# A change to a kernel

A Trainium2 kernel in raw Bass. Each change is traced through the code before it is run; then its result is given, and at the end why.

## The inputs

From the reference program:

~~~python
D_MODEL = 1024
BATCH = 1
SEQ = 1024
DEPTH = 2
CHUNK = 64
N_MIXERS = 2
EPS = 1e-6
RET_HEADS = 4
RET_QK_DIM = D_MODEL // RET_HEADS
RET_V_DIM = 2 * D_MODEL // RET_HEADS
RET_QK_WIDTH = RET_HEADS * RET_QK_DIM
RET_WIDTH = RET_HEADS * RET_V_DIM
ROPE_BASE = 10000.0
ATT_HEADS = 16
ATT_HEAD_DIM = 2 * D_MODEL // ATT_HEADS
ATT_WIDTH = ATT_HEADS * ATT_HEAD_DIM
LEFT_CHUNKS = 8
BAND = (LEFT_CHUNKS + 1) * CHUNK
MAX_REL = 2 * CHUNK
N_RET_LAYERS = (DEPTH + 1) // 2
N_ATT_LAYERS = DEPTH // 2
DEPTH_2 = 1
POOL_WINDOWS = (2, 4, 8, 16)
POOL_WIDTH = D_MODEL // 2
POOL_GROUP = POOL_WIDTH // len(POOL_WINDOWS)
N_HEADS = 8
QK_NOPE = 64
QK_ROPE = 32
QK_HEAD = QK_NOPE + QK_ROPE
V_HEAD = 64
ATTN_WIDTH = N_HEADS * V_HEAD
Q_LORA = D_MODEL // 4
KV_LORA = D_MODEL // 8
MIX_WIDTH = POOL_WIDTH + ATTN_WIDTH
IN_SPLITS = (POOL_WIDTH, POOL_WIDTH, Q_LORA, KV_LORA, QK_ROPE, ATTN_WIDTH)
IN_WIDTH = sum(IN_SPLITS)
ROPE_THETA = 10000.0
Q_BLOCK = 128
def setup_inputs(seed=0):
    out = dict(first_inputs(seed))
    for name, value in second_inputs(seed + 1).items():
        if name != "x":
            out[name + "_2"] = value
    return out
def setup_inputs(seed=0):
    import zlib
    import numpy as np
    out = dict(_drawn_inputs(seed))
    spreads = {}
    factors = {'att_q_g': 8.0,
     'att_k_g': 8.0,
     'att_rel_bias': 2.772,
     'ada_b_2': 6.256,
     'norm_g_2': 6.959,
     'pool_scale_2': 8.0,
     'g_q_lat_2': 8.0,
     'w_uq_2': 5.587,
     'g_kv_lat_2': 8.0,
     'g_qnorm_2': 8.0,
     'g_knorm_2': 8.0}
    for name, (base, spread) in spreads.items():
        noise = np.random.default_rng([zlib.crc32(name.encode()), seed]).standard_normal(out[name].shape)
        drawn = base * np.exp(spread * noise) if base else spread * noise
        out[name] = __import__('jax').numpy.asarray(drawn.astype(out[name].dtype))
    for name, factor in factors.items():
        out[name] = (out[name] * factor).astype(out[name].dtype)
    return out
~~~

## The kernel

This version passes the check below. Parts that the changes do not touch are left out, as marked.

~~~python
from contextlib import ExitStack
import math
import numpy as np
import concourse.bass as bass
from concourse import mybir
F32 = mybir.dt.float32
F32R = mybir.dt.float32r
I32 = mybir.dt.int32
ALU = mybir.AluOpType
ACT = mybir.ActivationFunctionType
AX = mybir.AxisListType
P = 128
D = 1024
S = 1024
NT = S // P
# ... lines 16 to 30 left out
LH, LQK, LNOPE, LROPE, LV = 8, 96, 64, 32, 64
QLAT, KVLAT = 256, 128
LATW = QLAT + KVLAT + LROPE
HR = LROPE // 2
# ... lines 35 to 96 left out
def build_program(nc, t):
    with ExitStack() as ctx:
# ... lines 99 to 122 left out
        def place(name, at, shape, dt=F32):
            size = 4 * int(np.prod(shape[1:]))
            assert at * 1024 + size <= ARENA * 1024, (name, at, size)
            with ExitStack() as own:
                if at:
                    own.enter_context(nc.sbuf_tensor(f"below_{name}", [P, int(at * 256)], F32))
                return own.enter_context(nc.sbuf_tensor(name, shape, dt))
# ... lines 130 to 143 left out
        ang = place("ang", 186, [P, S])
        turns = place("turns", 190, [P, S])
        ada_c = place("ada_c", 164, [P, ADA, 512])
        acc = place("acc", 182, [P, 512])
        m_rowbuf = place("m_rowbuf", 184, [P, 512])
        u_sq = place("u_sq", 196, [P, 1024])
        gate = place("gate", 196, [P, D])
        o_tmp = place("o_tmp", 200, [P, 2, 512])
        cos = place("cos", 196, [P, S])
        sin = place("sin", 200, [P, S])
        r_q = [place(f"r_q{n}", at, [P, 2, S]) for n, at in enumerate((164, 96))]
        r_k = [place(f"r_k{n}", at, [P, 2, S]) for n, at in enumerate((172, 104))]
        r_v = [place(f"r_v{n}", 32 + 16 * n, [P, NT, 512]) for n in range(2)]
        r_g = [place(f"r_g{a}", 64 * a, [P, RH, 4, 512]) for a in range(2)]
        r_olo = [place(f"r_olo{a}", 64 * a, [P, RH, 4, 512], F32R) for a in range(2)]
        r_ohi = [place(f"r_ohi{a}", (32, 96)[a], [P, RH, 4, 512], F32R) for a in range(2)]
        r_s = place("r_s", 112, [P, 2, S])
        r_tmp = place("r_tmp", 180, [P, 2, S])
        r_decay = [place(f"r_decay{n}", at, [P, NT * P]) for n, at in enumerate((188, 120))]
        r_junk = place("r_junk", 124, [P, 512])
        a_at = (164, 96, 108, 52)
        a_q = [place(f"a_q{n}", at, [P, NT, P]) for n, at in enumerate(a_at)]
        a_k = [place(f"a_k{n}", at + 4, [P, NT, P]) for n, at in enumerate(a_at)]
        a_v = [place(f"a_v{n}", at + 8, [P, NT, P]) for n, at in enumerate(a_at)]
        a_g = [place(f"a_g{a}", 64 * a, [P, AH, 512]) for a in range(2)]
        a_olo = [place(f"a_olo{a}", 64 * a, [P, AH, 512], F32R) for a in range(2)]
        a_ohi = [place(f"a_ohi{a}", (32, 96)[a], [P, AH, 512], F32R) for a in range(2)]
        a_p = place("a_p", 176, [P, 3, BANDW])
        a_pT = place("a_pT", 184, [P, 2, BANDW])
        a_bias = place("a_bias", 189, [P, 2, BANDW])
        l_lat = place("l_lat", 164, [P, NT, LATW])
        l_u = place("l_u", 177, [P, 4, PADW])
        l_sum = place("l_sum", 193.25, [P, 2, PADW])
        l_pw = place("l_pw", 201.5, [P, 4, P])
        l_edge = place("l_edge", 203.5, [P, 4, 2, 8])
        l_e8 = place("l_e8", 203.75, [P, 2, 8])
        cos2 = place("cos2", 0, [P, NT, HR])
        sin2 = place("sin2", 0.5, [P, NT, HR])
        l_fr = place("l_fr", 1, [P, 3, NT, HR])
        l_qlhi = place("l_qlhi", 96, [P, 2, S], F32R)
        l_qllo = place("l_qllo", 104, [P, 2, S], F32R)
        l_klhi = place("l_klhi", 4, [P, S], F32R)
        l_kllo = place("l_kllo", 8, [P, S], F32R)
# ... lines 187 to 193 stand in the diff
        l_o = [place(f"l_o{a}", 64 + 16 * a, [P, KD, 512]) for a in range(2)]
        l_olo = [place(f"l_olo{a}", 64 + 16 * a, [P, KD, 512], F32R) for a in range(2)]
        l_ohi = [place(f"l_ohi{a}", 96 + 16 * a, [P, KD, 512], F32R) for a in range(2)]
        l_t = [[[place(f"l_t{n}{k}{low}", 96 + 16 * n + 8 * k + 4 * low, [P, NT, P], F32R) for low in range(2)]
                for k in range(2)] for n in range(2)]
        l_p = place("l_p", 48, [P, 3, S])
        l_pT = [[[place(f"l_pT{low}{n}{c}", at, [P, 4, 2 * P], F32R) for c, at in enumerate(row)]
                 for n, row in enumerate(rows)] for low, rows in enumerate((((144, 148), (152, 156)), ((160, 60), (196, 200))))]
        l_half = place("l_half", 136 + 2 * ((OUT[2, 0] + 3) % RING), [P, 512])
        raw_mix = [place(f"raw_mix{j}", 4 * j, [P, 1024]) for j in range(4)]
        sb("arena", [P, ARENA * 256])
        ld = [sem(f"raw_in{j}") for j in range(5)]
        w_rounded, w_split, w_used = sem("w_rounded"), sem("w_split"), sem("w_used")
        sums_done = sem("sums_done")
        m1s_done = sem("m1s_done")
        ev = sem("ev")
        p_silu, p_unit = sem("p_silu"), sem("p_unit")
        u_sums, u_roots = sem("u_sums"), sem("u_roots")
        chain = sem("chain")
        stored = {c: sem(f"stored_{c}") for c in QUADS}
        const_in, pos_in, late_in = sem("const_in"), sem("pos_in"), sem("late_in")
        c_ready, dve_init = sem("c_ready"), sem("dve_init")
        ada_in = [[sem(f"ada_in{n}{c}") for c in range(3)] for n in range(4)]
        first_acc = sem("first_acc")
        cols_done, cols_ready = sem("cols_done"), sem("cols_ready")
        cols_in = sem("cols_in")
        rope_reduced, rope_tables = sem("rope_reduced"), sem("rope_tables")
        m_in, m_acc, m_red, m_row, m_st = (
            sem(n) for n in ("m_in", "m_acc", "m_red", "m_row", "m_st"))
        x_got = [sem(f"x_got{n}") for n in range(4)]
        x1_got = [sem(f"x1_got{n}") for n in range(4)]
        n_sq, n_root, n_rr, n_xn = (sem(n) for n in ("n_sq", "n_root", "n_rr", "n_xn"))
        n_turned, n_act, n_dve = sem("n_turned"), sem("n_act"), sem("n_dve")
        x_sums, x_round, x_split = sem("x_sums"), sem("x_round"), sem("x_split")
        o_round, o_split = sem("o_round"), sem("o_split")
        o_done, o_free, o_x = sem("o_done"), sem("o_free"), sem("o_x")
        gate_in = sem("gate_in")
        x_saved = [sem(f"x_saved{n}") for n in range(4)]
        rqk_in = [sem(f"rqk_in{n}") for n in range(2)]
        rv_in = [sem(f"rv_in{n}") for n in range(2)]
        rg_in = [sem(f"rg_in{n}") for n in range(RH)]
        rd_in = [sem(f"rd_in{n}") for n in range(2)]
        r_rope, r_sdone, r_sready, r_odone, r_sq, r_root, r_rinv, r_gated, r_turned, r_evac = (
# ... lines 237 to 245 left out
        (l_pads, l_sums, l_roots, l_latok, l_diff, l_ydone, l_yready, l_lturned, l_lhi, l_llo, l_rcopied,
         l_updone, l_upfree, l_sq, l_rr, l_qdone, l_kdone, l_kchain, l_sdone, l_max, l_neg, l_exp, l_rinv, l_prob,
         l_vhi, l_vfree, l_phi, l_half_ok, l_headhi, l_pdone, l_pevac, l_odone, l_gated) = (
            sem(n) for n in ("l_pads", "l_sums", "l_roots", "l_latok", "l_diff", "l_ydone", "l_yready",
                             "l_lturned", "l_lhi", "l_llo", "l_rcopied", "l_updone", "l_upfree", "l_sq", "l_rr",
                             "l_qdone", "l_kdone", "l_kchain", "l_sdone", "l_max", "l_neg", "l_exp", "l_rinv",
# ... lines 252 to 300 left out
                if ring is w_lo:
                    return up_lo[kind[1] // 2][:, kind[1] % 2]
                return (w_hi if kind[1] < 4 else w_lo)[:, n % RING]
            if kind[0] == "P":
                nw = BLOCKS[kind[1]][3]
                return ring[:, n % RING].rearrange("p (k n) -> p k n", k=2)[:, :, 0:nw]
            return ring[:, n % RING]
        def out_rows(l, pair):
            half = PAIRS[l] // 2
            c, k = divmod(2 * pair, half)
            c %= 2
            if l == 0:
                return 32 * (k // 4) + 24 + 4 * c + k % 4
            if l == 1:
                return ATT0 + 40 * (k // 4) + 32 + 4 * c + k % 4
            return MIX0 + 40 + 8 * c + k
        def o_tiles(tensors, l, a, k, b):
            if l == 0:
                return tensors[a][:, k // 4, b, (k % 4) * P:(k % 4 + 1) * P]
            return tensors[a][:, k, b * P:(b + 1) * P]
        def o_pair(tensors, l, a, kp):
            if l == 0:
                return tensors[a][:, kp // 2, :, (kp % 2) * 256:(kp % 2) * 256 + 256]
            return tensors[a][:, 2 * kp:2 * kp + 2, :]
        o_raw = {0: r_g, 1: a_g, 2: l_o}
        o_hi = {0: r_ohi, 1: a_ohi, 2: l_ohi}
        o_lo = {0: r_olo, 1: a_olo, 2: l_olo}
        O_SPLITS = {0: 0, 1: 16, 2: 32}
        def o_split_count(l, a, kp):
            return O_SPLITS[l] + a * (PAIRS[l] // 4) + kp + 1
        def head_unit(heads, h, k):
            return k if h == 0 else (NT + 2) * (h - 1) + 2 + TURN_AT[heads][k] + k + 1
        def prob_unit(heads, e):
            h, i = divmod(e, NT)
            return (NT + 2) * h + 2 + i + (sum(i > at for at in TURN_AT[heads]) if h + 1 < heads else 0)
        def a_unit(h, k):
            return head_unit(AH, h, k)
        def a_prob_unit(e):
            return prob_unit(AH, e)
        l_tables_ = l_tables[:, :].rearrange("p (s e c m n) -> p s e c m n", s=2, e=2, c=2, m=NT)
        l_square = [l_squares[:, n, 0:LH * LQK] for n in range(2)]
        qk_stats = st[:, 0:2 * NT * LH].rearrange("p (s m h) -> p s m h", s=2, m=NT)
        DVE_SCALED = 4
# ... lines 344 to 355 stand in the diff
            return 2 * ((n + 3) % 4)
        def l_head_bank(n):
            bank = 6 if n == 1 else 4
            return psf[0:LQK, bank * 512:bank * 512 + S].rearrange("p (m n) -> p m n", m=NT)
        def l_rows(h):
            return slice(LV * (h % 2), LV * (h % 2) + LV)
        def a_tile(e):
            return e // NT, ORDER[e % NT]
        block = ctx.enter_context(nc.Block())
        @block.sync
        def _(sp):
            def load_raw(j, s):
                k0, nw = (4 if j in (R21, R22) else 0), BLOCKS[s][3]
                c0 = nw if j in (R12, R22) else 0
                w0 = BLOCKS[s][0] + k0
                sp.dma_start(raw_quad(j, s), t["w"][w0:w0 + 4, :, c0:c0 + nw].rearrange("k p n -> p k n"))\
                    .then_inc(ld[j], 16)
            def load_pair(l, p):
                j, _ = raw_pair(l, p)
                w0 = out_rows(l, p)
                sp.dma_start((raw_mix if l == 2 else raw)[j][:, :].rearrange("p (k n) -> p k n", k=2),
                             t["w"][w0:w0 + 2].rearrange("k p n -> p k n")).then_inc(ld[j], 16)
            def load_up(p):
                j, w0 = (R11, R12, R22)[p], MIX0 + 32 + (4, 0, 2)[p]
                sp.dma_start(raw[j][:, :].rearrange("p (k n) -> p k n", k=2),
                             t["w"][w0:w0 + 2].rearrange("k p n -> p k n")).then_inc(ld[j], 16)
            def next_pair(l, p):
                sp.wait_ge(w_split, OUT[l, 0] + 2 * (p - 4) + 2)
                load_pair(l, p)
            def store(s, quad):
                n = SILU.index(s) if s in SILU else UNIT.index(s) if s in UNIT else None
                kind = BLOCKS[s][2]
                if kind == "silu":
                    sp.wait_ge(p_silu, 4 * n + QUADS.index(quad) + 1)
                elif kind == "unit":
                    sp.wait_ge(p_unit, 4 * n + QUADS.index(quad) + 1)
                else:
                    sp.wait_ge(ev, evicted(s, quad))
                a, c = int(quad[1]) - 1, int(quad[2]) - 1
                buf = quad_tile(quads[quad], s)
                if BLOCKS[s][1] == "F":
                    rows, columns = slice(256 * c, 256 * c + 256), slice(512 * a, 512 * a + 512)
                    src = buf
                else:
                    nw = BLOCKS[s][3]
                    rows, columns = slice(512 * a, 512 * a + 512), slice(nw * c, nw * c + nw)
                    src = quads[quad][:, 0:4 * nw].rearrange("p (b n) -> p b n", b=4)
                sp.dma_start(rows_of(s)[rows, columns].rearrange("(b p) n -> p b n", p=P), src)\
# ... lines 404 to 415 left out
            def x_load(l, a, b):
                src = t["x"] if l == 0 else t["res"]
                m = 4 * a + b
                sp.dma_start(x_in[:, b], src[m * P:(m + 1) * P, :]).then_inc(x_got[b], 16)
# ... lines 420 to 622 left out
                sp.wait_ge(a_odone, NT * AH)
                out_loads(1, FIRST_BLOCK[2] if LAST > 1 else None)
            if LAST > 1:
                def l_second():
                    in_memory(LAT)
                    sp.dma_start(l_lat[:, :, :], rows_of(LAT).rearrange("(m p) n -> p m n", p=P)).then_inc(l_latin, 16)
                def l_first():
                    in_memory(LU)
                    sp.wait_ge(n_turned, 48)
                    for n in range(4):
                        sp.dma_start(l_u[:, n, PAD:PAD + S], rows_of(LU)[n * P:(n + 1) * P, :]).then_inc(l_uin[n], 16)
                    sp.dma_start(l_pw[:, :, :], t["pool_w"]).then_inc(l_consts, 16)
                    sp.dma_start(l_edge[:, :, :, :], t["edge"]).then_inc(l_consts, 16)
                    sp.dma_start(st[:, 184:192].bitcast(I32), t["pos2"]).then_inc(l_consts, 16)
                    sp.dma_start(qk_rows[:, 0], t["g_qnorm"][LNOPE:].partition_broadcast(P)).then_inc(l_consts, 16)
                    sp.dma_start(qk_rows[:, 1], t["g_knorm"][LNOPE:].partition_broadcast(P)).then_inc(l_consts, 16)
                def l_after(i):
                    sp.wait_ge(w_used, product_end(31, i))
                    if i == 0:
                        sp.dma_start(cos2[:, :, :], t["inv2"].partition_broadcast(P)).then_inc(l_consts, 16)
                    if i == 5:
                        in_memory(LGP)
                        for a in range(2):
                            sp.dma_start(l_o[a][:, 0:4], rows_of(LGP)[:, 512 * a:512 * a + 512].rearrange(
                                "(g p) n -> p g n", p=P)).then_inc(l_gpin, 16)
                    if i == 6:
                        in_memory(LGA)
                        for a in range(2):
                            sp.dma_start(l_o[a][:, 4:8], rows_of(LGA)[:, 512 * a:512 * a + 512].rearrange(
                                "(g p) n -> p g n", p=P)).then_inc(l_gain, 16)
                projections(2, {29: l_first, 30: l_second}, l_after)
                sp.wait_ge(l_pdone, 2 * head_unit(LH, LH - 1, 0) + 2)
                for n in range(4):
                    load_pair(2, n)
                sp.wait_ge(l_odone, NT * LH // 2)
                gate_load(2)
                out_loads(2, None)
            sp.wait_ge(m_st, 16 * (14 if LAST else 9))
            for b in range(4):
                sp.wait_ge(x_saved[b], 16 * 2 * (LAST + 1))
        @block.gpsimd
        def _(pool):
            def low(n):
# ... lines 666 to 693 stand in the diff
                        pool.tensor_tensor(l_p[:, e % 3], l_p[:, e % 3],
                                           st[:, 136 + e % 4:137 + e % 4].to_broadcast([P, S]), ALU.mult)\
                            .then_inc(l_prob, 1)
                        if 57 <= e < 60:
                            low(n + e - 57)
                    pool.wait_ge(l_gated, 2 * LH)
                if LAST < 2 or not OUT[2, 0] <= n < OUT[2, 0] + 3:
                    low(n)
        @block.tensor
        def _(pe):
            def product(out, a_hi_, a_lo_, b_hi_, b_lo_, first, last):
                pe.matmul(out, a_hi_, b_hi_, start=first, stop=False, skip_group_check=True)
                pe.matmul(out, a_hi_, b_lo_, start=False, stop=False, skip_group_check=True)
                return pe.matmul(out, a_lo_, b_hi_, start=False, stop=last, skip_group_check=True)
            def turn_half(l, a, tiles):
                pe.wait_ge(n_xn, 8 * l + 4 * a + 4)
                for k in tiles:
                    if k >= 4:
                        turned_evac(pe, l, a, k - 4)
                    for b in range(4):
                        tr = pe.transpose(ps[:, 4 + k % 4, b * P:(b + 1) * P], xn[:, b, k * P:(k + 1) * P],
                                          ident[:, :])
                    tr.then_inc(n_turned, 1)
            def bank_wait(s, i):
                if i < 4 and s > 0:
                    pe.wait_ge(ev, evicted(s - 1, ("c21", "u2", "c12", "v")[i]))
                if i < 2 and s in FIRST_BLOCK[1:3]:
                    pe.wait_ge(o_free, 16 * FIRST_BLOCK.index(s) - 4)
                if i == 1 and s - 1 in ADA_BLOCKS:
                    pe.wait_ge(m_row, ADA_BLOCKS.index(s - 1) + 1)
                if i == 4:
                    pe.wait_ge(m1s_done, s + 1)
                if i > 4:
                    pe.wait_ge(ev, evicted(s, "c11" if i == 5 else "u3"))
            def block_product(l, s, i):
                v = VARIANTS[i]
                kind, nw = BLOCKS[s][1], BLOCKS[s][3]
                out = product_banks(s, i)
                bank_wait(s, i)
                for j in range(2):
                    n = PRODUCT[s, i] + j
                    pe.wait_ge(w_split, n + 1)
                    if s == FIRST_BLOCK[l]:
# ... lines 737 to 937 left out
            if LAST > 1:
                projections(2)
                pe.wait_ge(ev, evicted(31, "c21"))
                pe.wait_ge(l_latok, 2)
                for n in range(3):
                    if n == 2:
                        pe.wait_ge(ev, evicted(31, "c12"))
                    for m in range(NT):
                        c = (n + 2) % 3
                        tr = pe.transpose(psf[:, n * 1024 + m * P:][:, 0:P], l_lat[:, m, c * P:(c + 1) * P],
                                          ident[:, :])
                    tr.then_inc(l_lturned, 1)
                for n in range(4):
                    if n == 0:
                        pe.wait_ge(l_diff, 4)
                        pe.wait_ge(l_consts, 16 * 6)
                    else:
                        pe.wait_ge(l_llo, n)
                    for a in range(2):
                        pe.matmul(ps[:, y_bank(n) + a], l_pw[:, n], l_u[:, n, PAD + 512 * a:PAD + 512 * a + 512],
                                  start=True, stop=True).then_inc(l_ydone, 1)
                for u in range(2 * NT):
                    if u < 4:
                        pe.wait_ge(l_llo, max(1, u))
                        pe.wait_ge(l_yready, 2 * u + 2)
                    elif u < NT + 4:
                        pe.wait_ge(l_vfree, u - 3)
                    else:
                        pe.wait_ge(l_upfree, u - 3 - NT)
                    if u in (0, NT):
                        pe.wait_ge(w_split, UP[1 if u == 0 else 5] + 1)
                    bank, tok = up_bank(u), slice((u % NT) * P, (u % NT + 1) * P)
                    for c in range(2):
                        if u < NT:
                            n = UP[c]
                            mm = product(ps[:, bank + c], l_klhi[:, tok], l_kllo[:, tok], w_ring(w_hi, n),
                                         w_ring(w_lo, n), True, True)
                        else:
                            for k in range(2):
                                n = UP[2 + 2 * c + k]
                                mm = product(ps[:, bank + c, 0:384], l_qlhi[:, k, tok], l_qllo[:, k, tok],
                                             w_ring(w_hi, n)[:, 0:384], w_ring(w_lo, n)[:, 0:384], k == 0, k == 1)
                    if u == 2 * NT - 1:
                        mm.then_inc(w_used, 6)
# ... lines 982 to 988 stand in the diff
                    if n > 1:
                        pe.wait_ge(l_pevac, 2 * n)
                    for m in range(NT):
                        tr = pe.transpose(l_head_bank(n)[:, m], (l_k if k else l_q)[:, m, h * LQK:(h + 1) * LQK],
                                          ident[:, :])
                    tr.then_inc(l_pdone, 2)
                def l_scores(e):
                    h, i = divmod(e, NT)
                    if i == 0:
                        pe.wait_ge(l_pevac, 2 * head_unit(LH, h, 1) + 2)
                    if e >= 2:
                        pe.wait_ge(l_exp, e - 1)
                    (q_hi, q_lo), (k_hi, k_lo) = l_t[h % 2]
                    for c in range(2):
                        keys = slice(4 * c, 4 * c + 4)
                        mm = product(ps[:, 2 * (e % 2) + c].rearrange("p (m n) -> p m n", m=4), q_hi[0:LQK, i],
                                     q_lo[0:LQK, i], k_hi[0:LQK, keys], k_lo[0:LQK, keys], True, True)
                    mm.then_inc(l_sdone, 1)
                def l_turn(e):
                    pe.wait_ge(l_prob, e + 1)
                    for c in range(2):
                        pe.wait_ge(l_pevac, 2 * prob_unit(LH, e) + c - 1)
                        for n in range(4 * c, 4 * c + 4):
                            tr = pe.transpose(psf[:, 4 * 512 + n * P:][:, 0:P], l_p[:, e % 3, n * P:(n + 1) * P],
                                              ident[:, :])
                        tr.then_inc(l_pdone, 1)
                def l_values(pair):
                    h, i = divmod(2 * pair, NT)
                    pe.wait_ge(l_pevac, 2 * prob_unit(LH, 2 * pair + 1) + 2)
                    if h and i % 4 == 0:
                        pe.wait_ge(l_gated, 2 * h - 1 + i // 4)
                    out = ps[:, 6 + i // 4, (i % 4) * P:(i % 4 + 2) * P]
                    for n in range(NT):
                        for low in range(2):
                            mm = pe.matmul(out, l_v[:, n, h].rearrange("p e n -> p (e n)"), l_pT[low][pair % 2][n // 4][:, n % 4],
                                           start=(n == 0 and low == 0), stop=(n == NT - 1 and low == 1),
                                           skip_group_check=True)
                    mm.then_inc(l_odone, 1)
                l_turn_head(0, 0)
                l_turn_head(0, 1)
                l_scores(0)
                l_scores(1)
                for e in range(LH * NT):
# ... lines 1032 to 1052 left out
        def _(act):
# ... lines 1054 to 1075 left out
            def stats(l, a, b):
                e = 8 * l + 4 * a + b
                src = x_first if l == 0 and a else x_in
# ... lines 1079 to 1084 left out
                act.activation(xn[:, b], src[:, b], ACT.Square, accum_out=n_st[:, 0, l, 4 * a + b:4 * a + b + 1])\
# ... lines 1086 to 1284 left out
            if LAST > 1:
# ... lines 1286 to 1305 left out
                for u in range(2 * NT):
# ... lines 1307 to 1314 left out
                    if u < NT:
                        kv = ps[:, bank:bank + 2].rearrange("p c n -> p (c n)").rearrange("p (h n) -> p h n", h=LH)
                        act.activation(l_k[:, m].rearrange("p (h n) -> p h n", h=LH)[:, :, 0:LNOPE],
                                       kv[:, :, 0:LNOPE], ACT.Copy)
                        own = l_v[:, m].rearrange("p (g e) f n -> p g e f n", e=2)
                        src = kv[:, :, LNOPE:].rearrange("p (g e) n -> p g e n", e=2)
                        act.activation(own[:, :, 0, 0], src[:, :, 0], ACT.Copy)
                        act.activation(own[:, :, 1, 1], src[:, :, 1], ACT.Copy).then_inc(l_vhi, 1)
                    else:
                        act.activation(l_q[:, m].rearrange("p (c n) -> p c n", c=2), ps[:, bank:bank + 2, 0:384],
                                       ACT.Copy).then_inc(l_upfree, 1)
# ... lines 1326 to 1330 left out
                    else:
                        act.wait_ge(l_upfree, u - NT + 1)
                    if u >= 2:
                        act.wait_ge(l_sums, 2 + u - 1)
                    act.activation(l_square[u % 2], (l_k if u < NT else l_q)[:, m], ACT.Square).then_inc(l_sq, 1)
# ... lines 1336 to 1388 left out
        def _(dve):
# ... lines 1390 to 1394 left out
            def normalized(l, a, b):
                e = 8 * l + 4 * a + b
                r = n_st[:, 1, l, 4 * a + b:4 * a + b + 1]
                src = x_first if l == 0 and a else x_in
# ... lines 1399 to 1401 left out
                dve.tensor_scalar(xn[:, b], src[:, b], r, None, ALU.mult).then_inc(n_xn, 1)
            def turned(l, a, k):
                dve.wait_ge(n_turned, 8 * half_of(l, a) + k + 1)
                dst = x_raw[("a11", "a12", "a21", "a22")[2 * a + k // 4]]
                dve.tensor_scalar(dst[:, k % 4], ps[:, 4 + k % 4], cols[:, l, 1, k:k + 1], cols[:, l, 0, k:k + 1],
                                  ALU.mult, ALU.add).then_inc(n_dve, 1)
# ... lines 1408 to 1412 left out
            def operand_sum(l, v):
                left, op, right = {"s1": ("a21", ALU.add, "a22"), "s2": ("s1", ALU.subtract, "a11"),
# ... lines 1415 to 1439 left out
            def evict(s, what):
# ... lines 1441 to 1450 left out
                dve.tensor_tensor(quad_tile(buf, s), quad_tile(base, s), product_banks(s, i), ALU.add)\
                    .then_inc(ev, 1)
            def unit_sums(s, quad):
# ... lines 1454 to 1456 left out
                dve.tensor_reduce(u_st[:, 0, q], u_sq[:, :].rearrange("p (m n) -> p m n", m=8), AX.X, ALU.add)\
                    .then_inc(u_sums, 1)
            def unit_scale(s, quad):
# ... lines 1460 to 1463 left out
                dve.tensor_tensor(whole, whole, u_st[:, 1, q].unsqueeze(2).to_broadcast([P, 8, P]), ALU.mult)\
                    .then_inc(p_unit, 1)
            def modulation(n, third):
                which = (0, 0, 1, 1, 1, 1, 1, 1, 2, 2, 2, 2, 2, 2)[n]
                c = ccol[:, 3 if which == 2 else 0]
# ... lines 1469 to 1472 left out
                for k in ((0, 1, 2), (3, 4, 5), (6, 7))[third]:
                    other = ada_c[:, KD] if k == 0 else acc[:, :]
                    ins = dve.scalar_tensor_tensor(acc[:, :], ada_c[:, k], c[:, k:k + 1], other, ALU.mult, ALU.add)
# ... lines 1476 to 1553 left out
            def output_tile(l, q, b):
# ... lines 1555 to 1569 left out
                dve.tensor_tensor(x_in[:, b, cut], x_in[:, b, cut], o_tmp[:, n % 2], ALU.add).then_inc(o_x, 1)
# ... lines 1571 to 1574 left out
            def outputs(l):
                half = PAIRS[l] // 4
                if l < LAST:
                    dve.wait_ge(cols_in, 32 * (l + 1))
                    dve.wait_ge(late_in, 48)
                    dve.scalar_tensor_tensor(cols[:, l + 1, 1], cols[:, l + 1, 1], 1.0, norm_col[:, l + 1], ALU.add,
# ... lines 1581 to 1611 left out
            for n, piece in enumerate((0, 2, 3)):
                total = acc_first[:, piece]
                for k in range(ADA):
                    if k % 3 == 0:
                        dve.wait_ge(ada_in[piece][k // 3], 16)
                    src = ada_first[piece][:, k]
                    if k == 0:
                        link(dve.tensor_scalar(total, src, ccol[:, 0, 0:1], None, ALU.mult))
                    elif k < KD:
                        link(dve.scalar_tensor_tensor(total, src, ccol[:, 0, k:k + 1], total, ALU.mult, ALU.add))
                    else:
                        dve.tensor_tensor(total, total, src, ALU.add).then_inc(first_acc, 1)
# ... lines 1624 to 1627 left out
            dve.scalar_tensor_tensor(cols[:, 0, 1], ps[:, 0, KD:2 * KD], 1.0, norm_col[:, 0], ALU.add, ALU.mult)\
# ... lines 1629 to 1638 left out
            def r_rope_step(h, n):
                src = (r_q if n < 3 else r_k)[h % 2]
                first, second = src[:, 0], src[:, 1]
# ... lines 1642 to 1652 left out
                else:
                    dve.tensor_tensor(first, first, r_tmp[:, 1], ALU.subtract)
                    dve.tensor_tensor(second, second, r_tmp[:, 0], ALU.add).then_inc(r_rope, 1)
            def r_angles(step):
# ... lines 1657 to 1665 left out
                if n == 0:
                    link(dve.tensor_scalar(turns[:, :], ang[:, :], 1.0 / TWO_PI, quarter, ALU.mult, ALU.add))
                elif n == 1:
                    link(dve.tensor_scalar(turns[:, :], turns[:, :], MAGIC, MAGIC, ALU.add, ALU.subtract))
                elif n == 2:
                    link(dve.scalar_tensor_tensor(table[:, :], turns[:, :], -C1, ang[:, :], ALU.mult, ALU.add))
                elif n < 5:
                    link(dve.scalar_tensor_tensor(table[:, :], turns[:, :], -C2 if n == 3 else -C3, table[:, :],
                                                  ALU.mult, ALU.add))
                elif n == 5:
                    link(dve.tensor_scalar(table[:, :], table[:, :], quarter * TWO_PI, math.pi, ALU.add, ALU.min))
# ... lines 1677 to 1705 left out
            def r_back(e):
                h, i = divmod(e, NT)
                dve.wait_ge(r_turned, e + 1)
                dve.tensor_tensor(r_g[i // 4][:, h, i % 4].rearrange("p (c n) -> p c n", c=4),
                                  ps[:, 6 + e % 2].rearrange("p (c n) -> p c n", c=4),
                                  gn_col[:, 4 * h:4 * h + 4].unsqueeze(2).to_broadcast([P, 4, P]), ALU.mult)\
# ... lines 1712 to 1729 left out
            if LAST > 0:
# ... lines 1731 to 1736 left out
                def a_maxima(e):
# ... lines 1738 to 1745 left out
                    dve.tensor_tensor_reduce(a_p[:, e % 3, 0:w], psf[:, (e % 2) * 1024:(e % 2) * 1024 + w],
                                             a_bias[:, h % 2, BANDW - w:], 1.0, -3.0e38, ALU.add, ALU.max,
# ... lines 1748 to 1774 left out
            if LAST > 1:
# ... lines 1776 to 1778 left out
                def l_early(s, point):
# ... lines 1780 to 1785 left out
                    if (s, point) in ((30, 3), (31, 0)):
# ... lines 1787 to 1792 left out
                        dve.tensor_reduce(st[:, 8 * n:8 * n + 8], sq, AX.X, ALU.add).then_inc(l_sums, 1)
                        dve.wait_ge(l_sums, n + 1)
                    if (s, point) == (31, 2):
                        dve.wait_ge(l_roots, 1)
                        link(dve.reciprocal(st[:, 16:32], st[:, 16:32]))
                        for n, (lo, width) in enumerate(lat_parts):
                            part = l_lat[:, :, lo:lo + width]
                            r = st[:, 16 + 8 * n:24 + 8 * n].unsqueeze(2).to_broadcast([P, NT, width])
                            dve.tensor_tensor(part, part, r, ALU.mult).then_inc(l_latok, 1)
                def windows(n, before):
# ... lines 1803 to 1806 left out
                    link(dve.tensor_tensor(l_sum[:, 0, 1:PADW], l_u[:, n, 1:PADW], l_u[:, n, 0:PADW - 1],
                                           ALU.add))
                    cur, reach, lo, high = 0, 1, 1, PADW
                    while 2 * reach < window:
                        lo, high = lo + reach, high - reach
                        link(dve.tensor_tensor(l_sum[:, 1 - cur, lo:high], l_sum[:, cur, lo - reach:high - reach],
                                               l_sum[:, cur, lo + reach:high + reach], ALU.add))
# ... lines 1814 to 1836 left out
                                                 l_o[a][:, n], ALU.mult, ALU.mult).then_inc(l_yready, 1)
                lat_low(0)
                dve.wait_ge(l_consts, 16 * 6)
                fr, angle, turn = l_fr[:, 0], l_fr[:, 1], l_fr[:, 2]
                link(dve.tensor_copy(fr[:, :, 0], st[:, 184:192].bitcast(I32)))
                link(dve.tensor_tensor(angle, cos2[:, :, :], fr[:, :, 0:1].to_broadcast([P, NT, HR]), ALU.mult))
                for table, quarter in ((sin2, 0.0), (cos2, 0.25)):
                    link(dve.tensor_scalar(turn, angle, 1.0 / TWO_PI, quarter, ALU.mult, ALU.add))
                    link(dve.tensor_scalar(turn, turn, MAGIC, MAGIC, ALU.add, ALU.subtract))
                    link(dve.scalar_tensor_tensor(table[:, :, :], turn, -C1, angle, ALU.mult, ALU.add))
                    link(dve.scalar_tensor_tensor(table[:, :, :], turn, -C2, table[:, :, :], ALU.mult, ALU.add))
                    link(dve.scalar_tensor_tensor(table[:, :, :], turn, -C3, table[:, :, :], ALU.mult, ALU.add))
                    link(dve.tensor_scalar(table[:, :, :], table[:, :, :], quarter * TWO_PI, math.pi, ALU.add,
                                           ALU.min))
                    dve.tensor_scalar(table[:, :, :], table[:, :, :], -math.pi, None, ALU.max).then_inc(rope_reduced, 1)
                lat_low(1)
                lat_low(2)
                dve.wait_ge(w_split, PRODUCT[31, 6] + 2)
                dve.tensor_copy(l_k[:, :, :].rearrange("p m (h n) -> p m h n", h=LH)[:, :, :, LNOPE:],
                                l_lat[:, :, QLAT + KVLAT:].unsqueeze(2).to_broadcast([P, NT, LH, LROPE]))\
                    .then_inc(l_rcopied, 1)
                dve.wait_ge(l_rcopied, 1)
                gated_pool(0)
                gated_pool(1)
                dve.wait_ge(rope_tables, 4)
                for n in range(2):
                    for e in range(2):
                        row = qk_rows[:, n, e * HR:(e + 1) * HR].unsqueeze(1).to_broadcast([P, NT, HR])
                        for c, table in enumerate((cos2, sin2)):
                            dve.tensor_tensor(l_tables_[:, n, e, c], table[:, :, :], row, ALU.mult)
                link(dve.tensor_scalar(gains[:, 10:11], gains[:, 10:11], LQK ** -0.5, None, ALU.mult))
                gated_pool(2)
                gated_pool(3)
                def qk_sums(u):
                    dve.wait_ge(l_sq, u + 1)
                    dve.tensor_reduce(qk_stats[:, u // NT ^ 1, u % NT], l_square[u % 2].rearrange(
                        "p (h n) -> p h n", h=LH), AX.X, ALU.add).then_inc(l_sums, 1)
                    dve.wait_ge(l_sums, 2 + u + 1)
                def one_over(u):
                    dve.wait_ge(l_roots, u + 2)
                    r = qk_stats[:, u // NT ^ 1, u % NT]
                    if u < DVE_SCALED:
                        link(dve.reciprocal(r, r))
# ... lines 1880 to 1888 stand in the diff
                    dve.tensor_tensor(x1, x1, cos1, ALU.mult)
# ... lines 1890 to 1896 stand in the diff
                        dve.wait_ge(l_ydone, 8)
                    kv = ps[:, up_bank(u):up_bank(u) + 2].rearrange("p c n -> p (c n)").rearrange("p (h n) -> p h n", h=LH)
                    own = l_v[:, u].rearrange("p (g e) f n -> p g e f n", e=2)
                    src = kv[:, :, LNOPE:].rearrange("p (g e) n -> p g e n", e=2)
                    dve.tensor_tensor(own[:, :, 0, 1], src[:, :, 0], own[:, :, 0, 0].bitcast(F32), ALU.subtract)
                    dve.tensor_tensor(own[:, :, 1, 0], src[:, :, 1], own[:, :, 1, 1].bitcast(F32), ALU.subtract)\
                        .then_inc(l_vfree, 1)
# ... lines 1904 to 1915 stand in the diff
                    dve.wait_ge(l_sdone, e + 1)
                    dve.tensor_reduce(st[:, 128 + e % 4:129 + e % 4], psf[:, (e % 2) * 1024:(e % 2) * 1024 + S],
                                      AX.X, ALU.max).then_inc(l_max, 1)
                    dve.wait_ge(l_max, e + 1)
                    dve.tensor_scalar(st[:, 132 + e % 4:133 + e % 4], st[:, 128 + e % 4:129 + e % 4],
                                      qk_stats[:, 0, i, h:h + 1], -1.0, ALU.mult, ALU.mult).then_inc(l_neg, 1)
                def l_inverse(e):
                    dve.wait_ge(l_exp, e + 1)
                    r = st[:, 136 + e % 4:137 + e % 4]
                    dve.reciprocal(r, r).then_inc(l_rinv, 1)
                def l_prob_low(e):
                    for c in range(2):
                        dve.wait_ge(l_phi, 2 * e + c + 1)
                        high, low = (l_pT[n][e // 2 % 2][c][:, :, e % 2 * P:e % 2 * P + P] for n in range(2))
                        dve.tensor_tensor(low, ps[:, 4 + c].rearrange("p (m n) -> p m n", m=4), high.bitcast(F32),
                                          ALU.subtract).then_inc(l_pevac, 1)
                def l_gate(h, a):
                    if h == 0 and a == 0:
                        dve.wait_ge(l_gain, 32)
                    dve.wait_ge(l_odone, 4 * h + 2 * a + 2)
                    tile = l_o[a][l_rows(h), 4 + h // 2]
                    dve.wait_ge(l_half_ok, 2 * h + a + 1)
                    high = l_half[l_rows(h), :]
                    link(dve.tensor_tensor(high, ps[l_rows(h), 6 + a], high, ALU.add))
                    dve.tensor_tensor(tile, high, tile, ALU.mult).then_inc(l_gated, 1)
                def l_head_low(h, k):
                    dve.wait_ge(l_headhi, 2 * h + k + 1)
                    dve.scalar_tensor_tensor(l_t[h % 2][k][1][0:LQK], l_head_bank(head_unit(LH, h, k)),
                                             gains[0:LQK, 10 + k:11 + k], l_t[h % 2][k][0][0:LQK].bitcast(F32),
                                             ALU.mult, ALU.subtract).then_inc(l_pevac, 2)
                l_head_low(0, 0)
                l_head_low(0, 1)
                for e in range(2):
                    l_maxima(e)
                    l_inverse(e)
                for e in range(LH * NT):
                    h, i = divmod(e, NT)
                    turned_head = h + 1 < LH and i - 1 in TURN_AT[LH]
                    if e + 2 < LH * NT:
                        l_maxima(e + 2)
                    if turned_head:
                        l_head_low(h + 1, TURN_AT[LH].index(i - 1))
                        l_inverse(e + 2)
# ... lines 1959 to 1972 left out
def lay_out(inputs):
# ... lines 1974 to 2016 left out
    nope = [np.concatenate([f[n][0, :LNOPE], np.ones(P - LNOPE, np.float32)])[:, None]
# ... lines 2018 to 2043 left out
def kernel(**inputs):
# ... lines 2045 to 2051 left out
    t["res"] = nc.dram_tensor("res", (S, D), F32, kind="Internal").ap()
# ... lines 2053 to 2058 left out
~~~

## The check

Each version is built for the chip and then run in the instruction-level simulator with its race detector on. The run must end, and the outputs must be finite and agree with the reference within bounds. A version can fail by a data race, a semaphore race, a deadlock, NaN or inf, wrong values, a read of memory that it has not written, or a refusal by the build. The simulator fills memory that was never written with NaN and refuses most reads of bytes that still belong to an earlier tile. The race detector takes semaphore waits and drains, with what follows from them, as order. Queue order serves between TensorE's matmuls and transposes, except in the row-tile case below; on another engine it does not order a compute instruction's write after an earlier compute instruction's read, whatever the distance. It also counts as data races, when nothing orders them, two engines on one PSUM bank and 32-partition quadrant, reads included; two matmuls from different row tiles of one tiling mode into one bank and quadrant; and two Pool instructions in which different Q7 cores both read or both write the same 16 partitions, the cores being counted from each operand's start partition. A wait on an engine's compute instruction covers its earlier compute instructions. Most reads of SBUF or PSUM bytes last written under another tensor's name are refused, padding included.

## Change 1, to the kernel above

~~~diff
--- before.py
+++ after.py
@@ -187,7 +187,7 @@
         l_squares = place("l_squares", 120, [P, 2, S])
         l_tables = place("l_tables", 160, [P, S])
         up_lo = [place(f"up_lo{n}", 144 + 4 * j, [P, 2, 512], F32R) for n, j in enumerate((R11, R12, R22))]
-        l_scratch = place("l_scratch", 196, [P, 4, LH, HR])
+        l_scratch = place("l_scratch", 196, [P, 4, 4, LH, HR])
         l_q = place("l_q", 0, [P, NT, LH * LQK])
         l_k = place("l_k", 24, [P, NT, LH * LQK])
         l_v = place("l_v", 164, [P, NT, LH, 2, LV], F32R)
@@ -344,12 +344,12 @@
         def scale_keys(engine, m):
             x = l_k[:, m].rearrange("p (h n) -> p h n", h=LH)
             return engine.tensor_tensor(x, x, qk_stats[:, 1, m].unsqueeze(2).to_broadcast([P, LH, LQK]), ALU.mult)
-        def rope_parts(src, m):
-            x = src[:, m].rearrange("p (h n) -> p h n", h=LH)
-            return x[:, :, LNOPE:LNOPE + HR], x[:, :, LNOPE + HR:]
-        def rope_tables_of(which, m):
-            return [[l_tables_[:, which, e, c, m].unsqueeze(1).to_broadcast([P, LH, HR]) for c in range(2)]
-                    for e in range(2)]
+        def rope_parts(src, g):
+            x = src[:, 4 * g:4 * g + 4].rearrange("p m (h n) -> p m h n", h=LH)
+            return x[:, :, :, LNOPE:LNOPE + HR], x[:, :, :, LNOPE + HR:]
+        def rope_tables_of(which, g):
+            return [[l_tables_[:, which, e, c, 4 * g:4 * g + 4].unsqueeze(2).to_broadcast([P, 4, LH, HR])
+                     for c in range(2)] for e in range(2)]
         def up_bank(u):
             return 2 * ((u + 3) % 4)
         def y_bank(n):
@@ -666,28 +666,29 @@
                 pool.wait_ge(w_rounded, n + 1)
                 pool.tensor_tensor(w_ring(w_lo, n), w_source(n), w_ring(w_hi, n).bitcast(F32), ALU.subtract)\
                     .then_inc(w_split, 1)
-            def key_rope(m):
+            def key_rope(g):
                 def chained(ins, n):
                     ins.then_inc(l_kchain, 1)
-                    pool.wait_ge(l_kchain, 4 * m + n)
-                pool.wait_ge(l_rr, m + 1)
-                if m >= DVE_SCALED:
-                    chained(scale_keys(pool, m), 1)
-                else:
-                    pool.sem_inc(l_kchain, 1)
-                x1, x2 = rope_parts(l_k, m)
-                (cos1, sin1), (cos2_, sin2_) = rope_tables_of(1, m)
+                    pool.wait_ge(l_kchain, 7 * g + n)
+                for m in range(4 * g, 4 * g + 4):
+                    pool.wait_ge(l_rr, m + 1)
+                    if m >= DVE_SCALED:
+                        chained(scale_keys(pool, m), m - 4 * g + 1)
+                    else:
+                        pool.sem_inc(l_kchain, 1)
+                x1, x2 = rope_parts(l_k, g)
+                (cos1, sin1), (cos2_, sin2_) = rope_tables_of(1, g)
                 pool.tensor_tensor(l_scratch[:, 0], x1, sin1, ALU.mult)
-                chained(pool.tensor_tensor(l_scratch[:, 1], x2, sin2_, ALU.mult), 2)
+                chained(pool.tensor_tensor(l_scratch[:, 1], x2, sin2_, ALU.mult), 5)
                 pool.tensor_tensor(x1, x1, cos1, ALU.mult)
-                chained(pool.tensor_tensor(x2, x2, cos2_, ALU.mult), 3)
+                chained(pool.tensor_tensor(x2, x2, cos2_, ALU.mult), 6)
                 pool.tensor_tensor(x1, x1, l_scratch[:, 1], ALU.subtract)
-                chained(pool.tensor_tensor(x2, x2, l_scratch[:, 0], ALU.add), 4)
+                chained(pool.tensor_tensor(x2, x2, l_scratch[:, 0], ALU.add), 7)
             end = len(WSLOTS) if LAST == 2 else PRODUCT[FIRST_BLOCK[LAST + 1], 0]
             for n in range(end):
                 if LAST == 2 and n == OUT[2, 0]:
-                    for m in range(NT):
-                        key_rope(m)
+                    for g in range(2):
+                        key_rope(g)
                     pool.sem_inc(l_kdone, 1)
                     for e in range(LH * NT):
                         pool.wait_ge(l_rinv, e + 1)
@@ -982,7 +983,7 @@
                     else:
                         mm.then_inc(l_updone, 1)
                 pe.wait_ge(l_upfree, NT)
-                pe.wait_ge(l_qdone, NT)
+                pe.wait_ge(l_qdone, 2)
                 pe.wait_ge(l_kdone, 1)
                 def l_turn_head(h, k):
                     n = head_unit(LH, h, k)
@@ -1880,9 +1881,10 @@
                         scale_keys(dve, u).then_inc(l_rr, 1)
                     else:
                         dve.reciprocal(r, r).then_inc(l_rr, 1)
-                def q_rope(m):
-                    x1, x2 = rope_parts(l_q, m)
-                    (cos1, sin1), (cos2_, sin2_) = rope_tables_of(0, m)
+                def q_rope(g):
+                    dve.wait_ge(l_upfree, 4 * g + 4)
+                    x1, x2 = rope_parts(l_q, g)
+                    (cos1, sin1), (cos2_, sin2_) = rope_tables_of(0, g)
                     t1, t2 = l_scratch[:, 2], l_scratch[:, 3]
                     dve.tensor_tensor(t1, x1, sin1, ALU.mult)
                     link(dve.tensor_tensor(t2, x2, sin2_, ALU.mult))
@@ -1890,7 +1892,7 @@
                     link(dve.tensor_tensor(x2, x2, cos2_, ALU.mult))
                     dve.tensor_tensor(x1, x1, t2, ALU.subtract)
                     dve.tensor_tensor(x2, x2, t1, ALU.add).then_inc(l_qdone, 1)
-                    dve.wait_ge(l_qdone, m + 1)
+                    dve.wait_ge(l_qdone, g + 1)
                 def value_low(u):
                     dve.wait_ge(l_vhi, u + 1)
                     if u == 0:
@@ -1904,12 +1906,14 @@
                 for u in range(2 * NT + 1):
                     if u < NT:
                         value_low(u)
+                    if u == 2 * NT - 1:
+                        q_rope(1)
                     if u < 2 * NT:
                         qk_sums(u)
                     if u:
                         one_over(u - 1)
-                    if u > NT:
-                        q_rope(u - 1 - NT)
+                    if u == NT + 4:
+                        q_rope(0)
                 dve.wait_ge(l_rr, 2 * NT)
                 def l_maxima(e):
                     h, i = divmod(e, NT)
~~~

### Trace

**Step 1. The hunks.**
- `l_scratch` grows from `[P, 4, LH, HR]` to `[P, 4, 4, LH, HR]`, still at 196.
- `rope_parts` and `rope_tables_of` take a group `g` of four token tiles instead of one tile `m`, and views gain a dimension.
- `key_rope(g)` on Pool goes through four tiles, scaling those with `m >= DVE_SCALED`, then rotates the four together. `l_kchain` moves by 7 per group instead of 4 per tile, and the caller loops over two groups.
- PE waits `l_qdone` for 2 instead of `NT`.
- `q_rope(g)` on the Vector engine waits `l_upfree` for `4 * g + 4`, rotates four tiles of `l_q`, and waits `l_qdone` for `g + 1`.
- The `2 * NT + 1` loop calls `q_rope(0)` at the end of trip `NT + 4` and `q_rope(1)` in trip `2 * NT - 1`, before `qk_sums(u)`.

**Step 2. Space and aliasing of `l_scratch`.** The new size is 4*4*8*16*4 = 8192 bytes, so 196 to 204 KiB. `l_pT` has a 4 KiB piece at 200 that already ends at 204, so the arena reaches that far. The scratch now also covers `l_sum` up to 201.375, `l_pw` (201.5 to 203.5), `l_edge` and `l_e8`. Slots 0 and 1 (Pool) cover 196 to 200; slots 2 and 3 (Vector) cover 200 to 204.

Can `q_rope` overwrite `l_pw` while PE reads it? The readers are the eight pooling matmuls that increment `l_ydone`, and `value_low(0)` has `dve.wait_ge(l_ydone, 8)`, ahead of both `q_rope` calls. Can Pool overwrite `l_sum` bytes? The printed window sums run on the Vector engine, and Pool waits `l_rr`, which that engine increments later. Later semaphore waits on Vector's own `l_sums` cover its earlier reads. The readers of `l_edge` and `l_e8` lie in left-out lines. The later `l_pT` pieces at 196 and 200 are written after PE has passed `l_qdone` and `l_kdone`. No conflict appears on the printed lines.

**Step 3. Operand shapes.** `x1` is `[P, 4, 8, 16]` with steps 768, 96 and 1. The table view is `[P, 4, 8, 16]` with steps 16, 0 and 1. The scratch slot is `[P, 4, 8, 16]`, contiguous. Each has three free dimensions besides the partition one; the Trainium skill's page on DVE scalar operands describes the tensor-tensor layout as three 3-D patterns, and the SBUF page takes the partition from dim 0 apart from the element steps. All start at partition 0 in SBUF, which Pool and Vector may both use. The shapes agree.

**Step 4. `l_kchain`.** For g = 0, tiles 0 to 3 are below `DVE_SCALED = 4`, so four `sem_inc` bring it to 4. The second scratch product brings 5 and Pool waits 5; then 6 and 7. For g = 1, tile 4 scales and waits 7 + 1 = 8, then 9, 10, 11; the rotation waits 12, 13, 14. Every increment has one total to meet. The wait for 7 stands between group 0's scratch reads and group 1's scratch writes. The wait for 5 covers the reads of `x1` and `x2` before they are overwritten. Pool's cores each stay in their own partitions. The chain holds.

**Step 5. Keys against ScalarE.** Does Pool rotate a key tile that ScalarE is still squaring? `pool.wait_ge(l_rr, m + 1)` is met by `one_over(m)`, which follows `qk_sums(m)` and its `dve.wait_ge(l_sq, u + 1)`. Each of the four tiles has its own wait, so the squares are complete.

**Step 6. `l_qdone` and possible deadlock.** Two calls give two increments, PE waits for 2, and the Vector waits are for 1 and 2. The new `l_upfree` waits for 4 and 8 are fed by ScalarE's eight query copies. Could the last copy depend on Vector work placed after `q_rope(1)`? PE's unit 15 needs `l_upfree` 4. The printed ScalarE waits before copy 15 concern earlier units: `Square(14)` waits `l_sums` for 15, met by `qk_sums(12)`. Vector reaches trip 15 having done `qk_sums(14)` and `one_over(13)`. No cycle shows in the printed lines.

**Step 7. `q_rope(0)` against the squares.** Group 0 is query tiles 0 to 3, units 8 to 11. The call is at the end of u = 12, after `qk_sums(12)` waited `l_sq` for 13. Squares 8 to 11 are covered, and `l_upfree` 4 covers the copies. This call is ordered.

**Step 8. `q_rope(1)` against the squares.** Group 1 is query tiles 4 to 7, units 12 to 15. At u = 15 the new lines run first:

`if u == 2 * NT - 1: q_rope(1)`

and only then `qk_sums(u)`, whose `dve.wait_ge(l_sq, 16)` would cover the square of unit 15. The last `l_sq` value Vector has waited for is 15, in `qk_sums(14)`, so units 12, 13 and 14 are covered, and 15 is not.

Does the new `dve.wait_ge(l_upfree, 4 * g + 4)`, which is for 8, cover it? On ScalarE the eighth `l_upfree` increment is on the copy into `l_q[:, 7]`. The square then comes after it: `act.wait_ge(l_upfree, u - NT + 1)`, here 8, then `act.activation(l_square[u % 2], ... l_q)[:, m], ACT.Square).then_inc(l_sq, 1)`. So both engines are released by the same increment, and waiting for the copy says nothing about the later square.

Does the square's own wait help? `act.wait_ge(l_sums, 2 + u - 1)` is for 16. `l_sums` is 2 after the latents and 3 + u after `qk_sums(u)`, so 16 is reached by `qk_sums(13)`. That only orders the square after trip 13, not against `q_rope(1)`.

**Step 9. The bytes that meet.** `Square(15)` reads all 768 columns of `l_q[:, 7]`. `q_rope(1)` writes `x1` and `x2`, columns 64 to 95 of each head in `l_q[:, 4:8]`, which includes tile 7. Its first two products only fill scratch; after the `link` come the in-place `tensor_tensor(x1, x1, cos1, ...)` and the following writes. The link orders Vector with itself alone. A ScalarE read and a Vector write of the same SBUF bytes have no semaphore between them. If the write lands first, the norm of tile 7 would also be taken from rotated, gain-scaled values, so the order matters.

**Step 10. Weighing.** The layout, shapes, `l_kchain`, key ordering and `l_qdone` all close. `q_rope(1)` stands ahead of the only wait that covers the last query square. That missing order exists on every schedule, whichever engine gets there first, and wrong values would only be a possible consequence. The forecast is a data race on `l_q[:, 7]` between ScalarE's `Square` of unit 15 and the Vector rotation of group 1.

Verdict before the run: it fails with a data race (chance of passing: 4 in 100).

### Result

The version failed with a data race.

~~~text
RaceCondition: Single-core race (core 0)
WRITE(l_q) without proper synchronization with prior op READ(l_q) which is Activation instruction #1274, but this WRITE is only synchronized with Activation instructions through #1273.
Prior Instruction I-23033 : ACT Activation wait:S[l_sums]>=16 out=[dt.float32@l_squares_set+1024:[[2048, 128], [1, 768]]] in=[dt.float32@l_q_set+5376:[[6144, 128], [1, 768]], 0, 1, 0] func=ActivationFunctionType.Square  update:S[l_sq]++1
Current Instruction I-28308 : DVE TensorTensor wait:S[chain]>=252 out=[dt.float32@l_q_set+3136:[[6144, 128], [96, 32], [1, 16]]] in=[dt.float32@l_q_set+3136:[[6144, 128], [96, 32], [1, 16]], dt.float32@l_tables_set+64:[[1024, 128], [16, 4], [0, 8], [1, 16]]] op=AluOpType.mult 
~~~

## Trying a fix

Step 8 found it: the `ACT` Square waiting `l_sums` 16 is unit 15, reading 768 elements from 5376 = 7 * 768, and `DVE` writes `x1` from 3136 = 4 * 768 + 64. `q_rope(1)` must follow `qk_sums(15)`, whose `l_sq` 16 wait supplies the order.

~~~diff
--- before.py
+++ after.py
@@ -1907,8 +1907,8 @@
                     if u < NT:
                         value_low(u)
+                    if u < 2 * NT:
+                        qk_sums(u)
                     if u == 2 * NT - 1:
                         q_rope(1)
-                    if u < 2 * NT:
-                        qk_sums(u)
                     if u:
                         one_over(u - 1)
~~~

In trip 15 `qk_sums(15)` now waits `l_sq` for 16 before any rotation of group 1, so every query square is finished. `Square(15)` needs `l_sums` 16 from `qk_sums(13)`, so no cycle arises, and all counts stay. The remaining risk is the 8 KiB scratch, which covers the bytes of `l_edge` and `l_e8`, whose readers are left out; earlier waits likely cover them. Chance of passing: 91 in 100.

The patched version passed the check.

The pass confirms that, with `q_rope(1)` behind `qk_sums(15)`, the check finds no race, deadlock or wrong value; the patched version was not run on a chip. It cures the fault and keeps the grouped rotation. It gives up rotating group 1 ahead of the unit 15 sum. `dve.wait_ge(l_upfree, 4 * g + 4)` stays, now redundant. The forecast's "earlier waits likely cover them" was a guess at left-out lines.

## Why change 1 failed

The overview page of the Trainium skill decides the case: engines run in parallel and synchronize only through semaphores. Before the change `q_rope(7)` ran at `u` = 16, one trip after `qk_sums(15)` had waited `l_sq` for 16, so the last query square was finished before its tile was rotated. On a chip the square could take in already rotated columns and give a wrong norm (not run).

The trace in hindsight. The forecast was right, by the right cause; steps 8 and 9 decided it, and the message bears both out.

In step 10, "the only wait that covers" holds only as far as printed: `one_over(15)` also waits `l_roots` for 17 a trip later, and the lines that increment it are left out. Step 2's overlap and step 6's deadlock doubt rested partly on left-out lines; the patched version leaves the scratch placement alone, and its pass settles both for the check.

To carry over. When an in-place update is batched and moved ahead of a wait, check that the waits still ahead of it cover every earlier reader of every tile in the batch, not only the writers that filled them.
